# Layer 1 schedule of the hybrid trunk: vector-engine evacuation of projection tiles, RWKV post steps and the conformer layer-norm tail

A Trainium2 kernel in raw Bass, reviewed for correctness before it was run.

## The reference

~~~python
import jax, jax.numpy as jnp
from jax import lax
import numpy as np
D_MODEL = 1024
BATCH = 1
SEQ = 512
DEPTH = 2
RMS_EPS = 1e-6
LN_EPS = 1e-5
N_EVEN = (DEPTH + 1) // 2
N_ODD = DEPTH // 2
GLA_WIDTH = D_MODEL // 2
GLA_HEADS = 4
GLA_DK = GLA_WIDTH // 2 // GLA_HEADS
GLA_DV = GLA_WIDTH // GLA_HEADS
GLA_KEY = GLA_HEADS * GLA_DK
GLA_GATE_RANK = 16
GLA_TAU = 16.0
GLA_CHUNK = 64
SGU_WIDTH = D_MODEL - GLA_WIDTH
SGU_GROUPS = 4
SGU_GROUP_DIM = SGU_WIDTH // SGU_GROUPS
SGU_CHUNK = 128
EVEN_SPLITS = (GLA_KEY, GLA_KEY, GLA_WIDTH, GLA_WIDTH, GLA_GATE_RANK, SGU_WIDTH, SGU_WIDTH)
EVEN_IN = sum(EVEN_SPLITS)
RWKV_WIDTH = D_MODEL // 2
RWKV_HEAD = 64
RWKV_HEADS = RWKV_WIDTH // RWKV_HEAD
RWKV_DECAY_RANK = 32
RWKV_AAA_RANK = 32
RWKV_GATE_RANK = 96
RWKV_GN_EPS = 64e-5
RWKV_SPLITS = (RWKV_WIDTH, RWKV_WIDTH, RWKV_WIDTH, RWKV_DECAY_RANK, RWKV_AAA_RANK, RWKV_GATE_RANK)
RWKV_IN = sum(RWKV_SPLITS)
CONV_WIDTH = D_MODEL - RWKV_WIDTH
CONV_KERNEL = 31
ODD_IN = RWKV_IN + 2 * CONV_WIDTH
D_FF = 4 * D_MODEL
kernel_name = "hybrid_gla_sgu_rwkv7_conformer_trunk"
def _split(h, sizes):
    idx = [int(i) for i in np.cumsum(sizes)[:-1]]
    return jnp.split(h, idx, axis=-1)
def _rmsnorm(x, g):
    xf = x.astype(jnp.float32)
    y = xf * lax.rsqrt(jnp.mean(xf * xf, axis=-1, keepdims=True) + RMS_EPS)
    return (y * g.astype(jnp.float32)).astype(x.dtype)
def _layernorm(x, g, b, eps):
    mu = jnp.mean(x, axis=-1, keepdims=True)
    var = jnp.mean(jnp.square(x - mu), axis=-1, keepdims=True)
    return (x - mu) * lax.rsqrt(var + eps) * g.astype(jnp.float32) + b.astype(jnp.float32)
def _token_shift(x):
    return jnp.pad(x[:, :-1], ((0, 0), (1, 0), (0, 0)))
def _gla(q, k, v, g, alpha_lr, w_alpha2, b_alpha, gn_gain):
    B, T, _ = q.shape
    N = T // GLA_CHUNK
    log_a = jax.nn.log_sigmoid(alpha_lr @ w_alpha2.astype(jnp.float32) + b_alpha.astype(jnp.float32)) / GLA_TAU
    def heads(t, d):
        return t.reshape(B, N, GLA_CHUNK, GLA_HEADS, d).transpose(0, 3, 1, 2, 4)
    qh = heads(q, GLA_DK) * (GLA_DK ** -0.5)
    kh = heads(k, GLA_DK)
    vh = heads(v, GLA_DV)
    b = jnp.cumsum(heads(log_a, GLA_DK), axis=3)
    b_last = b[:, :, :, -1:, :]
    q_dec = qh * jnp.exp(b)
    k_dec = kh * jnp.exp(-b)
    k_state = kh * jnp.exp(b_last - b)
    mask = jnp.tril(jnp.ones((GLA_CHUNK, GLA_CHUNK), dtype=bool))
    att = jnp.where(mask, jnp.einsum('bhncd,bhnsd->bhncs', q_dec, k_dec), 0.0)
    o_intra = jnp.einsum('bhncs,bhnsv->bhncv', att, vh)
    def step(S, inp):
        qd, ks, vv, dl = inp
        o = jnp.einsum('bhcd,bhdv->bhcv', qd, S)
        S = S * dl[..., None] + jnp.einsum('bhcd,bhcv->bhdv', ks, vv)
        return S, o
    xs = (jnp.moveaxis(q_dec, 2, 0), jnp.moveaxis(k_state, 2, 0), jnp.moveaxis(vh, 2, 0),
          jnp.moveaxis(jnp.exp(b_last[:, :, :, 0, :]), 2, 0))
    S0 = jnp.zeros((B, GLA_HEADS, GLA_DK, GLA_DV), jnp.float32)
    _, o_inter = lax.scan(step, S0, xs)
    o = o_intra + jnp.moveaxis(o_inter, 0, 2)
    o = o * lax.rsqrt(jnp.mean(o * o, axis=-1, keepdims=True) + RMS_EPS)
    o = o.transpose(0, 2, 3, 1, 4).reshape(B, T, GLA_WIDTH) * gn_gain.astype(jnp.float32)
    return o * jax.nn.silu(g)
def _sgu(u, sv, ln_g, ln_b, w_s, b_s):
    B, T, _ = u.shape
    N = T // SGU_CHUNK
    u = jax.nn.gelu(u)
    sv = _layernorm(jax.nn.gelu(sv), ln_g, ln_b, LN_EPS)
    vh = sv.reshape(B, N, SGU_CHUNK, SGU_GROUPS, SGU_GROUP_DIM)
    mask = jnp.tril(jnp.ones((SGU_CHUNK, SGU_CHUNK), dtype=bool))
    w = jnp.where(mask[None], w_s.astype(jnp.float32), 0.0)
    s = jnp.einsum('gts,bnsgc->bntgc', w, vh) + b_s.astype(jnp.float32).T[:, :, None]
    return u * s.reshape(B, T, SGU_WIDTH)
def _rwkv7_scan(r, w, k, v, kk, a):
    B, T, H, N = r.shape
    def step(S, inp):
        r_t, w_t, k_t, v_t, kk_t, a_t = inp
        sa = -jnp.einsum('bhvk,bhk->bhv', S, kk_t)
        S = (S * w_t[:, :, None, :] + sa[..., None] * (kk_t * a_t)[:, :, None, :]
             + v_t[..., None] * k_t[:, :, None, :])
        return S, jnp.einsum('bhvk,bhk->bhv', S, r_t)
    xs = tuple(jnp.moveaxis(t, 1, 0) for t in (r, w, k, v, kk, a))
    _, y = lax.scan(step, jnp.zeros((B, H, N, N), jnp.float32), xs)
    return jnp.moveaxis(y, 0, 1)
def _rwkv7(h, mu, w0, w2, a0, a2, g2, k_k, k_a, r_k, gn_g, gn_b):
    B, T, _ = h.shape
    f32 = jnp.float32
    h = h + (_token_shift(h) - h) * mu.astype(f32)
    r, k, v, xw, xa, xg = _split(h, RWKV_SPLITS)
    wlog = -jax.nn.softplus(-(w0.astype(f32) + jnp.tanh(xw) @ w2.astype(f32))) - 0.5
    decay = jnp.exp(-jnp.exp(wlog))
    a = jax.nn.sigmoid(a0.astype(f32) + xa @ a2.astype(f32))
    g = jax.nn.sigmoid(xg) @ g2.astype(f32)
    hd = lambda t: t.reshape(B, T, RWKV_HEADS, RWKV_HEAD)
    kk = hd(k * k_k.astype(f32))
    kk = kk / jnp.maximum(jnp.sqrt(jnp.sum(kk * kk, axis=-1, keepdims=True)), 1e-12)
    k = k * (1.0 + (a - 1.0) * k_a.astype(f32))
    rh, kh, vh = hd(r), hd(k), hd(v)
    y = _rwkv7_scan(rh, hd(decay), kh, vh, kk, hd(a))
    mu_y = jnp.mean(y, axis=-1, keepdims=True)
    var_y = jnp.mean(jnp.square(y - mu_y), axis=-1, keepdims=True)
    y = ((y - mu_y) * lax.rsqrt(var_y + RWKV_GN_EPS)).reshape(B, T, RWKV_WIDTH)
    y = y * gn_g.astype(f32) + gn_b.astype(f32)
    bonus = jnp.sum(rh * kh * r_k.astype(f32), axis=-1, keepdims=True) * vh
    y = y + bonus.reshape(B, T, RWKV_WIDTH)
    return y * g
def _conformer_conv(h, conv_w, conv_b, ln_g, ln_b):
    a, gate = _split(h, (CONV_WIDTH, CONV_WIDTH))
    z = a * jax.nn.sigmoid(gate)
    z = jnp.pad(z, ((0, 0), (CONV_KERNEL - 1, 0), (0, 0)))
    y = lax.conv_general_dilated(z, conv_w.astype(jnp.float32)[:, None, :], window_strides=(1,),
                                 padding='VALID', dimension_numbers=('NWC', 'WIO', 'NWC'),
                                 feature_group_count=CONV_WIDTH)
    y = y + conv_b.astype(jnp.float32)
    return jax.nn.silu(_layernorm(y, ln_g, ln_b, LN_EPS))
def setup_inputs(seed: int = 0) -> dict:
    key = jax.random.key(seed)
    keys = jax.random.split(key, 40)
    f32 = jnp.float32
    D = D_MODEL
    def nrm(i, shape, scale):
        return scale * jax.random.normal(keys[i], shape, f32)
    def gain(i, shape):
        return 1.0 + nrm(i, shape, 0.05)
    w0_ramp = jnp.linspace(-6.5, -1.5, RWKV_WIDTH, dtype=f32)
    return {
        "x": nrm(0, (BATCH, SEQ, D), 1.0),
        "norm_mix": gain(1, (DEPTH, D)),
        "norm_ffn": gain(2, (DEPTH, D)),
        "w_up": nrm(3, (DEPTH, D, D_FF), D ** -0.5),
        "w_down": nrm(4, (DEPTH, D_FF, D), D_FF ** -0.5),
        "norm_final": gain(5, (D,)),
        "even_w_in": nrm(6, (N_EVEN, D, EVEN_IN), D ** -0.5),
        "even_w_out": nrm(7, (N_EVEN, D, D), D ** -0.5),
        "gla_w_alpha2": nrm(8, (N_EVEN, GLA_GATE_RANK, GLA_KEY), GLA_GATE_RANK ** -0.5),
        "gla_b_alpha": nrm(9, (N_EVEN, GLA_KEY), 0.5),
        "gla_norm": gain(10, (N_EVEN, GLA_WIDTH)),
        "sgu_ln_g": gain(11, (N_EVEN, SGU_WIDTH)),
        "sgu_ln_b": nrm(12, (N_EVEN, SGU_WIDTH), 0.02),
        "sgu_w": nrm(13, (N_EVEN, SGU_GROUPS, SGU_CHUNK, SGU_CHUNK), SGU_CHUNK ** -0.5),
        "sgu_b": gain(14, (N_EVEN, SGU_GROUPS, SGU_CHUNK)),
        "odd_w_in": nrm(15, (N_ODD, D, ODD_IN), D ** -0.5),
        "odd_w_out": nrm(16, (N_ODD, D, D), D ** -0.5),
        "rwkv_mu": jax.random.uniform(keys[17], (N_ODD, RWKV_IN), f32),
        "rwkv_w0": w0_ramp[None, :] + nrm(18, (N_ODD, RWKV_WIDTH), 0.1),
        "rwkv_w2": nrm(19, (N_ODD, RWKV_DECAY_RANK, RWKV_WIDTH), 0.5 * RWKV_DECAY_RANK ** -0.5),
        "rwkv_a0": nrm(20, (N_ODD, RWKV_WIDTH), 0.1),
        "rwkv_a2": nrm(21, (N_ODD, RWKV_AAA_RANK, RWKV_WIDTH), RWKV_AAA_RANK ** -0.5),
        "rwkv_g2": nrm(22, (N_ODD, RWKV_GATE_RANK, RWKV_WIDTH), RWKV_GATE_RANK ** -0.5),
        "rwkv_k_k": 0.85 + nrm(23, (N_ODD, RWKV_WIDTH), 0.05),
        "rwkv_k_a": gain(24, (N_ODD, RWKV_WIDTH)),
        "rwkv_r_k": nrm(25, (N_ODD, RWKV_HEADS, RWKV_HEAD), 0.1),
        "rwkv_gn_g": gain(26, (N_ODD, RWKV_WIDTH)),
        "rwkv_gn_b": nrm(27, (N_ODD, RWKV_WIDTH), 0.02),
        "conv_w": nrm(28, (N_ODD, CONV_KERNEL, CONV_WIDTH), CONV_KERNEL ** -0.5),
        "conv_b": nrm(29, (N_ODD, CONV_WIDTH), 0.02),
        "conv_ln_g": gain(30, (N_ODD, CONV_WIDTH)),
        "conv_ln_b": nrm(31, (N_ODD, CONV_WIDTH), 0.02),
    }
def reference(x, norm_mix, norm_ffn, w_up, w_down, norm_final, even_w_in, even_w_out,
              gla_w_alpha2, gla_b_alpha, gla_norm, sgu_ln_g, sgu_ln_b, sgu_w, sgu_b,
              odd_w_in, odd_w_out, rwkv_mu, rwkv_w0, rwkv_w2, rwkv_a0, rwkv_a2, rwkv_g2,
              rwkv_k_k, rwkv_k_a, rwkv_r_k, rwkv_gn_g, rwkv_gn_b, conv_w, conv_b,
              conv_ln_g, conv_ln_b):
    for layer in range(DEPTH):
        j = layer // 2
        h = _rmsnorm(x, norm_mix[layer])
        if layer % 2 == 0:
            p = (h @ even_w_in[j]).astype(jnp.float32)
            q, k, v, g, alr, u, sv = _split(p, EVEN_SPLITS)
            o_a = _gla(q, k, v, g, alr, gla_w_alpha2[j], gla_b_alpha[j], gla_norm[j])
            o_b = _sgu(u, sv, sgu_ln_g[j], sgu_ln_b[j], sgu_w[j], sgu_b[j])
            m = jnp.concatenate([o_a, o_b], axis=-1).astype(x.dtype)
            x = x + m @ even_w_out[j]
        else:
            p = (h @ odd_w_in[j]).astype(jnp.float32)
            o_c = _rwkv7(p[..., :RWKV_IN], rwkv_mu[j], rwkv_w0[j], rwkv_w2[j], rwkv_a0[j],
                         rwkv_a2[j], rwkv_g2[j], rwkv_k_k[j], rwkv_k_a[j], rwkv_r_k[j],
                         rwkv_gn_g[j], rwkv_gn_b[j])
            o_d = _conformer_conv(p[..., RWKV_IN:], conv_w[j], conv_b[j], conv_ln_g[j], conv_ln_b[j])
            m = jnp.concatenate([o_c, o_d], axis=-1).astype(x.dtype)
            x = x + m @ odd_w_out[j]
        f = jnp.square(jax.nn.relu(_rmsnorm(x, norm_ffn[layer]) @ w_up[layer]))
        x = x + f @ w_down[layer]
    return _rmsnorm(x, norm_final)
_drawn_inputs = setup_inputs
def setup_inputs(seed=0):
    import zlib
    import numpy as np
    out = dict(_drawn_inputs(seed))
    spreads = {}
    factors = {'sgu_ln_g': 3.541,
     'sgu_ln_b': 8.0,
     'sgu_b': 2.71,
     'rwkv_w2': 4.418,
     'rwkv_a0': 6.561,
     'rwkv_k_k': 2.903,
     'rwkv_k_a': 2.846,
     'rwkv_gn_g': 5.918,
     'rwkv_gn_b': 28.963,
     'conv_b': 5.826,
     'conv_ln_g': 3.725,
     'conv_ln_b': 8.0,
     'gla_norm': 3.428}
    for name, (base, spread) in spreads.items():
        noise = np.random.default_rng([zlib.crc32(name.encode()), seed]).standard_normal(out[name].shape)
        drawn = base * np.exp(spread * noise) if base else spread * noise
        out[name] = __import__('jax').numpy.asarray(drawn.astype(out[name].dtype))
    for name, factor in factors.items():
        out[name] = (out[name] * factor).astype(out[name].dtype)
    return out
~~~

## The kernel before

This version passed the check below.

Parts that the change does not touch are left out, as marked.

~~~python
import concourse.bass as bass
from concourse import mybir
from contextlib import ExitStack
import numpy as np
D = 1024
SEQ = 512
FF = 4 * D
P = 128
KD = D // P
TT = SEQ // P
GLA_CHUNK = 64
RW_CHUNK = 128
TAPS = 31
CT = 4
HALF_K = FF // 2 // P
EXP_HALF = float(np.exp(-0.5))
LEVELS = 7
MIX0 = [1, 4, 4, 2, 2, 4, 4, 4, 4, 4, 4]
MIX1 = [2] * 11
OUTP = [2] * 4
MLPC = ([2] * 8 + [1] * 8) * 2
TILES = MIX0 + OUTP + MLPC + MIX1 + OUTP + MLPC
CHUNKS = len(TILES)
ROWS = [0, 2, 4, 3, 14, 15, 5, 7, 6, 1, 16, 17, 8, 10, 9, 18, 19, 11, 13, 12, 20, 21]
FIRST_TILE = [sum(TILES[:n]) for n in range(CHUNKS + 1)]
# ... lines 26 to 30 left out
COLS = {}
# ... lines 32 to 36 left out
NCOL = sum(n for _, n in COLS.values())
MSRC, MCOLS = {}, {}
for _name, _n, _times in [("gla", 128, 2), ("score", 256, 2), ("reset64", 128, 4), ("reset128", 128, 4)] \
        + [(f"lvl{a}{lv}", 64, 4) for lv in range(LEVELS) for a in ("X", "XT")]:
    MSRC[_name] = (sum(n for _, n in MSRC.values()), _n)
    MCOLS[_name] = (sum(n for _, n in MCOLS.values()), _n * _times)
NSRC = sum(n for _, n in MSRC.values())
NMASK = sum(n for _, n in MCOLS.values())
def build(nc, xT_in, weights, cols_in, mats_in, masks_in, sgu_ln_in, sgu_w_in, alpha_w_in, low_w_in, out):
    f32, f32r, u8 = mybir.dt.float32, mybir.dt.float32r, mybir.dt.uint8
    ALU, ACT, AX = mybir.AluOpType, mybir.ActivationFunctionType, mybir.AxisListType
    MUL, ADD, SUB = ALU.mult, ALU.add, ALU.subtract
    ctx = ExitStack()
    with ctx:
        def tensors(stack):
            def sb(name, shape, dt=f32):
                return stack.enter_context(nc.sbuf_tensor(name, shape, dt))
# ... lines 54 to 67 left out
        IDENT, ONES, BLK = mats[:, 0, :], mats[:, 1, :], mats[:, 2, :]
        EPS_RMS, EPS_LN, EPS_GN, ONE = (eps[:, i:i + 1] for i in range(4))
# ... lines 70 to 91 left out
        with ExitStack() as own:
# ... lines 93 to 113 left out
            S = sb("S", [P, 8, 2, P])
# ... lines 115 to 123 left out
        with ExitStack() as own:
            sb = tensors(own)
            AR = sb("AR", [P, 2, TT, 2, P])
# ... lines 127 to 132 left out
            SC = sb("SC", [P, 8, 512])
            X = sb("X", [P, 8, P])
            XT = sb("XT", [P, 8, P])
            TX = sb("TX", [P, 8, P])
# ... lines 137 to 149 left out
            sgate = dsh
            cv = sb("cv", [P, CT, SEQ])
            ym = sb("ym", [P, CT, SEQ])
            y = sb("y", [P, SEQ])
            ysq = sb("ysq", [P, SEQ])
            G = sb("G", [P, P])
            U = sb("U", [P, P])
# ... lines 157 to 159 left out
            dec = sb("dec", [P, 2, TT])
            om_ka = sb("om_ka", [P, CT])
        ps = ctx.enter_context(nc.psum_tensor("ps", [P, 8, 512], f32))
        def bank(b, a=0, c=512):
# ... lines 164 to 167 left out
        def s(name):
            if name not in sems:
                sems[name] = ctx.enter_context(nc.semaphore(name))
# ... lines 171 to 178 left out
        SIDE_BY_SIDE = [FIRST_TILE[n] + t for n in (N_MLP0, N_MIX1, N_MLP1) for t in range(2)]
# ... lines 180 to 185 left out
        NORMS = ["norm_mix0", "norm_ffn0", "norm_mix1", "norm_ffn1", "norm_final"]
# ... lines 187 to 205 left out
        TOK = {"v": (v_tok, 1), "sv": (sv, 5), "u": (u_tok, 7), "g": (g_tok, 9)}
        def quarters(tiles):
            return [("slice", t, q) for t in tiles for q in range(4)]
        def taps_in(c, counts):
            ends = [sum(counts[:i + 1]) for i in range(len(counts))]
            return [[("taps", c, e - n, e)] if n else [] for n, e in zip(counts, ends)]
        ORDER1 = [("slice", t, q) for q in range(4) for t in (0, 2)] + quarters([4])[:2] + [("zw", 0)] \
            + quarters([4])[2:3] + [("za", 0), ("decay_v", 0, 0), ("ksq", 0)] \
            + [("decay", 0, 1), ("decay_v", 0, 1)] + quarters([4])[3:] + [("ks", 0), ("ks_v", 0), ("decay", 0, 2)] \
            + [("decay_v", 0, 2)] + quarters([3]) + [("dyn", 0, 0)] + quarters([14]) \
            + [("dyn", 0, 1)] + quarters([15])[:3] + [("bonus", 0), ("slice", 15, 3)]
        FILL = {0: [5, 7, 6, 1, 16, 17], 1: [8, 10, 9, 18, 19], 2: [11, 13, 12], 3: [20, 21]}
        SCORE_N = {0: [1] * 6, 1: [1] * 6, 2: [1, 1, 1, 1, 0, 1], 3: [2, 2, 1, 1, 1, 1]}
        LEVEL_N = {0: [1] * 6, 1: [1] * 6, 2: [1, 1, 1, 1, 0, 0], 3: [0] * 6}
        STATE_N = {0: [2, 1] * 4, 1: [1] * 8, 2: [1, 0, 1, 0, 1, 0, 0, 0], 3: [0] * 8}
        LEVEL_TAPS = {0: [5, 5, 2, 4, 1, 2, 3], 1: [5, 5, 2, 2, 1, 1, 3], 2: [5, 5, 2, 2, 1, 1, 3],
                      3: [1, 3, 5, 2, 5, 4, 5]}
        for c in range(CT):
            gaps = quarters(FILL[c])
            def fill(n):
                took = gaps[:n]
                del gaps[:n]
                return took
            left = TAPS - sum(LEVEL_TAPS[c])
            taps = taps_in(c, LEVEL_TAPS[c] + ([left, 0, 0, 0] if c == 3 else
                                               [0, left // 2, left - left // 2, 0]))
            mid, end, late = [[] for _ in range(LEVELS)], [[] for _ in range(LEVELS)], []
            if c:
                for i, lv in enumerate((1, 2, 3, 5)):
                    mid[lv] += [("post", c - 1, i)]
                    end[lv] += [("post_v", c - 1, i)]
            if c + 1 < CT:
                mid[1] += [("zw", c + 1)]
                mid[2] += [("za", c + 1)]
                end[2] += [("decay_v", c + 1, 0)]
                mid[3] += [("decay", c + 1, 1), ("ksq", c + 1)]
                end[3] += [("decay_v", c + 1, 1)]
                mid[4] += [("ks", c + 1), ("decay", c + 1, 2)]
                end[4] += [("ks_v", c + 1), ("decay_v", c + 1, 2)]
                end[5] += [("dyn", c + 1, 0)]
                late += [("dyn", c + 1, 1)]
            for i in range(6):
                ORDER1 += [("scores", c, i)] + fill(SCORE_N[c][i])
            ORDER1 += taps[0]
            for lv in range(1, LEVELS):
                ORDER1 += [("tx", c, lv, 0), ("tx", c, lv, 1)] + mid[lv] + fill(LEVEL_N[c][lv - 1])
                ORDER1 += [("dx", c, lv, 0), ("dx", c, lv, 1)] + end[lv] + taps[lv]
            for n in range(TT):
                ORDER1 += [("g", c, n)] + fill(STATE_N[c][2 * n]) + [("u", c, n)] + fill(STATE_N[c][2 * n + 1])
                ORDER1 += [("st", c, n)] + (late if n == 0 else [])
                if c + 1 < CT and n == (3 if c == 2 else 2):
                    ORDER1 += [("bonus", c + 1)]
                ORDER1 += taps[LEVELS + n]
                if c == CT - 1 and n < 3:
                    ORDER1 += [("m", n)]
                if c == CT - 1 and n >= 1:
                    ORDER1 += [("conv_ln", n - 1)]
            ORDER1 += [("ysb", c)]
        ORDER1 += [("post", CT - 1, 0), ("post_v", CT - 1, 0), ("out", 0, 0, 3), ("post", CT - 1, 1),
                   ("out", 1, 0, 3), ("post", CT - 1, 2), ("conv_ln", 3), ("m", 3), ("m", 4), ("m", 5), ("m", 6),
                   ("post_v", CT - 1, 2), ("post", CT - 1, 3), ("post_v", CT - 1, 3), ("m", 7)]
        ORDER1 += [("out", 0, 3, 7), ("out", 1, 3, 7), ("out", 0, 7, 8), ("out", 1, 7, 8)]
        M_TILES = [0, 1, 2, 4, 5, 6, 7, 3]
        POS1 = {t: i for i, t in enumerate(ROWS)}
        RKV = ["k", "v", "r"]
        def g1(t):
            return FIRST_TILE[N_MIX1] + POS1[t]
        order, pieces = [], []
        for step in ORDER1:
            order += [step] + pieces[:1]
            pieces = pieces[1:]
            if step[0] == "slice" and step[2] == 3 and POS1[step[1]] % 2 == 1:
                pieces += [("cut", N_MIX1 + POS1[step[1]] // 2 + 2, part) for part in range(4)]
        ORDER1 = order + pieces
        def mu_col(t):
            if t < 2:
                return col("mu_low", t)
            return col("mu_" + RKV[(t - 2) % 3], (t - 2) // 3)
        @block.sync
        def _(sp):
            for k in range(0, KD, 2):
                sp.dma_start(x[:, k, :], xT_in[:, k, :]).then_inc(s(f"x_loaded{k}"), 16)
            for n in range(2):
                sp.dma_start(w_raw[:, n, :], weights[n, :, :]).then_inc(s(f"raw_loaded{n}"), 16)
            sp.dma_start(masks_f[:, :], masks_in).then_inc(s("masks_loaded"), 16)
            sp.dma_start(low_w[:, :, :], low_w_in).then_inc(s("low_w_loaded"), 16)
            sp.wait_ge(s("lo_done"), 1)
            sp.dma_start(w_raw[:, 0, :], weights[2, :, :]).then_inc(s("raw_loaded0"), 16)
            sp.wait_ge(s("h_ready"), KD)
            sp.wait_ge(s("mask_bytes"), len(MSRC))
            sp.dma_start(alpha_w[:, :], alpha_w_in).then_inc(s("alpha_w_loaded"), 16)
            sp.dma_start(sgu_ln[:, :, :], sgu_ln_in).then_inc(s("sgu_ln_loaded"), 16)
# ... lines 298 to 322 left out
        def _(act):
# ... lines 324 to 341 left out
            def mlp(layer):
                n0 = N_MLP1 if layer else N_MLP0
                for half in range(2):
# ... lines 345 to 356 left out
                    with act.Fori(1 - half, 4) as i:
                        for j in range(2):
# ... lines 359 to 364 left out
                            else:
                                cut_hi_loop(nu + 3, i, 4)
                    last = layer == 1 and half == 1
                    with act.Fori(0, 3 if last else 4) as i:
                        for j in range(2):
# ... lines 370 to 437 left out
            def m_hi(kk, b, count, scale=1.0):
                act.wait_ge(s("mtr_done"), count)
                act.activation(h_hi[:, kk, :], bank(b), ACT.Copy, scale=scale).then_inc(s("m_hi_done"), 1)
            steps = {"alpha": alpha, "loga": loga, "logb": logb, "tok": tok, "k": lambda c: kq("k", c), "q": lambda c: kq("q", c),
                     "ktok": ktok_, "ln": ln, "gla_o": gla_o}
            for name, *a in ORDER0:
                if name in steps:
                    steps[name](*a)
            for i in range(4):
                m_hi(4 + i, 6 + i % 2, i + 1)
# ... lines 448 to 455 left out
            norm(2)
            def slice_(t, q):
                if q != 3:
                    return
# ... lines 460 to 477 left out
            def cut(n, part):
                if part == 0:
                    act.wait_ge(s(f"raw_loaded{n % 2}"), 16 * (n // 2 + 1))
                    act.wait_ge(s("gemm_done"), FIRST_TILE[n - 1])
                at = slice(512 * part, 512 * part + 512)
                i = act.activation(w_hi[:, n % 2, at], w_raw[:, n % 2, at], ACT.Copy)
                if part == 3:
# ... lines 485 to 490 left out
            def za(c):
                act.wait_ge(s("za_done"), c + 1)
                act.activation(t_e[:, :], bank(6), ACT.Sigmoid, bias=col("a0", c)).then_inc(s("a_done"), 1)
            def decay(c, i):
                if i == 1:
                    act.wait_ge(s("cum_step"), 2 * c + 1)
# ... lines 497 to 504 left out
            def ksq(c):
                act.wait_ge(*evacuated(g1(2 + 3 * c)))
                act.activation(t_f[:, :], kx[:, :], ACT.Square, scale=col("k_k", c)).then_inc(s("ksq_done"), 1)
            def ks(c):
                act.wait_ge(s("ksum_done"), c + 1)
                act.activation(t_f[:, :], bank(6), ACT.Sqrt).then_inc(s("knorm_done"), 1)
            def scores(c, i):
                if i == 0:
                    if c:
# ... lines 514 to 516 left out
                if i == 5:
                    for b, (dst, name) in enumerate(((vtok, "vtok_done"), (btok, "btok_done"), (ktok, "ktok1_done"))):
                        act.wait_ge(s("tok_tr"), 3 * c + b + 1)
                        act.activation(dst[:, :, :], bank((2, 7, 2)[b]).rearrange("p (t n) -> p t n", n=P), ACT.Copy)\
                           .then_inc(s(name), 1)
            def tx(c, lv, b):
                B = 1 << lv
                at = (c * 6 + lv - 1) * 2 + b
                act.wait_ge(s("tx_mm"), at + 1)
                act.activation(half_of(TX, b, B, 0), as2(bank(2 + b, 0, 256), B), ACT.Copy)\
# ... lines 527 to 533 left out
            def ysb(c):
                act.wait_ge(s("y_mm"), 4 * c + 4)
                if c:
                    act.wait_ge(s("ym_done"), c)
                act.activation(y[:, :], bank(7), ACT.Copy).then_inc(s("y_sb"), 1)
            def post(c, i):
                if i == 1:
                    act.wait_ge(s("yc_done"), c + 1)
                    act.activation(ysq[:, :], y[:, :], ACT.Square).then_inc(s("ysq_done"), 1)
                if i == 2:
                    act.wait_ge(s("yvar_mm"), c + 1)
                    act.activation(ysq[:, :], bank(7), ACT.Sqrt, bias=EPS_GN, scale=1.0 / 64).then_inc(s("ysd_done"), 1)
                if i == 3:
                    act.wait_ge(s("yn_done"), c + 1)
                    act.activation(y[:, :], y[:, :], ACT.Identity, bias=col("gn_b", c), scale=col("gn_g", c))\
                       .then_inc(s("yg_done"), 1)
            def conv_ln(i):
                if i == 1:
                    for c in range(CT):
                        act.wait_ge(s("cc_done"), c + 1)
                        act.activation((t_a, t_b, t_d, t_e)[c][:, :], cv[:, c, :], ACT.Square).then_inc(s("csq_done"), 1)
                if i == 2:
                    act.wait_ge(s("cvar_mm"), CT)
                    act.activation(t_c[:, :], bank(5), ACT.Sqrt, bias=EPS_LN, scale=1.0 / 512).then_inc(s("csd_done"), 1)
                if i == 3:
                    for c in range(CT):
                        act.wait_ge(s("cn_done"), c + 1)
                        act.activation(cv[:, c, :], cv[:, c, :], ACT.Silu, bias=col("ln_b", c), scale=col("ln_g", c))\
                           .then_inc(s("cs_done"), 1)
            def m(i):
                k = M_TILES[i]
                act.wait_ge(s("gemm_done"), FIRST_TILE[N_OUT1])
                if k < CT:
                    act.wait_ge(s("ym_done"), k + 1)
                else:
                    act.wait_ge(s("cs_done"), k - CT + 1)
                act.activation(h_hi[:, k, :], ym[:, k, :] if k < CT else cv[:, k - CT, :], ACT.Copy)\
                   .then_inc(s("m_hi_done"), 1)
            steps = {"slice": slice_, "cut": cut, "zw": zw, "za": za, "decay": decay, "ksq": ksq, "ks": ks,
                     "scores": scores, "tx": tx, "g": g_, "u": u_, "ysb": ysb, "post": post, "conv_ln": conv_ln,
                     "m": m}
            for name, *a in ORDER1:
                if name in steps:
                    steps[name](*a)
            for n in range(N_OUT1, N_MLP1):
                if n == N_MLP1 - 1:
                    load_sqrt(3)
                cut_hi(n + 2)
            norm(3)
# ... lines 583 to 585 left out
        def _(pe):
# ... lines 587 to 589 left out
            def tile(g, slot, t, ks, hi, lo, i=0, per=0, q=None, wait_k=None):
                K = len(ks)
                lot = range(K) if q is None else range(q * K // 4, (q + 1) * K // 4)
                for k in lot:
                    if wait_k is not None:
                        pe.wait_ge(*wait_k(k))
                    for m, (w, r) in enumerate(cuts(slot, t * K + k, k, hi[:, k, :], lo[:, k, :])):
                        if k == 0 and m == 0:
                            if not isinstance(i, int):
                                pe.wait_ge(s(f"gemm_evac{g % 2}"), per * i + g // 2)
                            elif g >= 2:
                                pe.wait_ge(*freed(g))
                        mm = pe.matmul(bank(gb(g) if isinstance(i, int) else g % 2), w, r, start=(k == 0 and m == 0), stop=(k == K - 1 and m == 2))
                if lot[-1] == K - 1:
                    mm.then_inc(s("gemm_done"), 1)
# ... lines 605 to 623 left out
            def mlp(layer):
                n0 = N_MLP1 if layer else N_MLP0
                m = 2 * layer + 1
                for half in range(2):
                    nu, nd = n0 + 16 * half, n0 + 16 * half + 8
                    gu, gd = FIRST_TILE[nu], FIRST_TILE[nd]
                    def first_up(wait_k):
                        pe.wait_ge(s("lo_done"), nu + 1)
                        for k in range(KD):
                            pe.wait_ge(*wait_k(k))
                            for t in range(2):
                                if k == 0:
                                    pe.wait_ge(*freed(gu + t))
                                for m_, (w, r) in enumerate(cuts(nu % 2, t * KD + k, k, h_hi[:, k, :], h_lo[:, k, :])):
                                    mm = pe.matmul(bank(gb(gu + t)), w, r, start=(k == 0 and m_ == 0),
                                                   stop=(k == KD - 1 and m_ == 2))
                                if k == KD - 1:
                                    mm.then_inc(s("gemm_done"), 1)
# ... lines 642 to 656 left out
                    for j in range(2):
                        pe.wait_ge(s("lo_done"), nd + j + 1)
                        pe.wait_ge(s("relu_done"), relus - 1 + j)
                        for k in range(HALF_K):
                            if j == 0:
                                pe.wait_ge(*evacuated(gd - HALF_K + k))
                            for m_, (w, r) in enumerate(cuts((nd + j) % 2, k, k, f_hi[:, k, :], f_lo[:, k, :])):
                                mm = pe.matmul(bank((gd + j) % 2), w, r, start=(k == 0 and m_ == 0),
                                               stop=(k == HALF_K - 1 and m_ == 2))
                        mm.then_inc(s("gemm_done"), 1)
                    with pe.Fori(1, 4) as i:
# ... lines 668 to 670 left out
            def out_proj(n0, n1, ready):
                for n in range(n0, n1):
                    pe.wait_ge(s("lo_done"), n + 1)
                    for t in range(2):
                        tile(FIRST_TILE[n] + t, n % 2, t, range(KD), h_hi, h_lo,
                             wait_k=ready if n == n0 and t == 0 else None)
            pe.wait_ge(s("mats_loaded"), 16)
            stat(0)
# ... lines 679 to 687 left out
            def tok(kind, half, t):
# ... lines 689 to 694 left out
                for k in range(KD):
                    hh, hl = h_hi[:, k, t * P:t * P + P], h_lo[:, k, t * P:t * P + P]
                    wh, wl = w_hi[:, n % 2, k * 256:k * 256 + 256], w_lo[:, n % 2, k * 256:k * 256 + 256]
                    for m, (a, b) in enumerate(((hh, wh), (hh, wl), (hl, wh))):
                        mm = pe.matmul(bank(g % 2, 0, 256), a, b, start=(k == 0 and m == 0), stop=(k == KD - 1 and m == 2))
                mm.then_inc(s("gemm_done"), 1)
            def kq(n, c):
# ... lines 702 to 712 left out
            def att_(t):
# ... lines 714 to 716 left out
                for h in range(4):
                    r = slice(64 * (h % 2), 64 * (h % 2) + 64)
                    at = P * (h // 2)
                    mm = pe.matmul(bank(6 + h % 2, at, at + P), k_dec[r, h // 2, t * P:t * P + P],
                                   q_dec[r, h // 2, t * P:t * P + P], start=True, stop=True)
                mm.then_inc(s("att_mm"), 1)
            def kv(n):
                pe.wait_ge(s("ktok_done"), n // 4 + 1)
                pe.wait_ge(s("eend_done"), 2)
                if n >= 2:
                    pe.wait_ge(s("S_done"), 2 * (n - 1))
                r = slice(64 * (n % 2), 64 * (n % 2) + 64)
                for c in range(2):
                    for h2 in range(2):
# ... lines 731 to 734 left out
            def gla_o(t):
# ... lines 736 to 744 left out
                for h in range(4):
                    hr = slice(64 * (h % 2), 64 * (h % 2) + 64)
                    at, ah = P * (h // 2), 256 * (h % 2) + P * (h // 2)
                    for e in range(2):
# ... lines 749 to 765 left out
            def m_tr(src, i, b, count):
                for t in range(TT):
                    mm = pe.transpose(bank(b, P * t, P * t + P), src[:, t, P * i:P * i + P], IDENT)
                mm.then_inc(s("mtr_done"), 1)
            steps = {"alpha": alpha, "loga": loga, "tok": tok, "k": lambda c: kq(3, c), "q": lambda c: kq(4, c),
                     "ktok": ktok_, "att": att_, "kv": kv, "gla_o": gla_o, "sgu": sgu}
            for name, *a in ORDER0:
                if name in steps:
                    steps[name](*a)
            for i in range(4):
                pe.wait_ge(s("ob_done"), 16)
# ... lines 777 to 788 left out
            stat(2)
            def slice_(t, q):
                g = g1(t)
                at = g - FIRST_TILE[N_MIX1]
# ... lines 793 to 804 left out
            def za(c):
                pe.wait_ge(s("sw_done"), c + 1)
                pe.matmul(bank(6), low_w[32:64, 0, c * P:c * P + P], low0[32:64, :], start=True, stop=True)\
                  .then_inc(s("za_done"), 1)
            def ks(c):
                pe.wait_ge(s("ksq_done"), c + 1)
                pe.wait_ge(s("a_done"), c + 1)
                pe.matmul(bank(6), BLK, t_f[:, :], start=True, stop=True).then_inc(s("ksum_done"), 1)
            def bonus(c):
                pe.wait_ge(s("rk_done"), c + 1)
                pe.wait_ge(s("knorm_done"), c + 1)
                pe.matmul(bank(6), BLK, rx[:, :], start=True, stop=True).then_inc(s("bonus_mm"), 1)
            def scores(c, i):
                pe.wait_ge(s("rt_done"), c + 1)
                for yy in range(2 * i, 2 * i + 2) if i < 4 else ():
# ... lines 820 to 848 left out
            def tx(c, lv, b):
                B = 1 << lv
# ... lines 851 to 853 left out
                else:
                    pe.wait_ge(s("xt_upd"), (6 * c + lv - 2) * 2 + b + 1)
                for yy in range(4 * b, 4 * b + 4):
                    mm = pe.matmul(as2(bank(2 + b, 64 * (yy % 4), 64 * (yy % 4) + 64), B), SC[:, yy, 0:P], half_of_one(X, yy, B, 0),
                                   start=True, stop=True)
                mm.then_inc(s("tx_mm"), 1)
            def dx(c, lv, b):
                B = 1 << lv
                pe.wait_ge(s("tx_done"), (6 * c + lv - 1) * 2 + b + 1)
                for yy in range(4 * b, 4 * b + 4):
                    if lv < LEVELS - 1:
# ... lines 865 to 885 left out
            def u_(c, n):
# ... lines 887 to 890 left out
                mm.then_inc(s("u_mm"), 1)
            def st(c, n):
                pe.wait_ge(s("u_done"), 4 * c + n + 1)
                if c and n == 0:
# ... lines 895 to 908 left out
                mm.then_inc(s("y_mm"), 1)
            def post(c, i):
                if i == 0:
                    pe.wait_ge(s("y_sb"), c + 1)
# ... lines 913 to 918 left out
                if i == 3:
                    pe.wait_ge(s("low_act"), 2)
                    pe.wait_ge(s("ysd_done"), c + 1)
                    pe.matmul(bank(7), low_w[0:96, 1, c * P:c * P + P], low1[0:96, :], start=True, stop=True)\
                      .then_inc(s("gate_mm"), 1)
            def conv_ln(i):
                if i == 0:
                    for c in range(CT):
# ... lines 927 to 946 left out
            steps = {"slice": slice_, "zw": zw, "za": za, "ks": ks, "bonus": bonus, "scores": scores, "tx": tx,
                     "dx": dx, "g": g_, "u": u_, "st": st, "post": post, "conv_ln": conv_ln, "out": out_}
            for name, *a in ORDER1:
                if name in steps:
                    steps[name](*a)
            out_proj(N_OUT1 + 1, N_MLP1, None)
            stat(3)
# ... lines 954 to 956 left out
        def _(dve):
            tt, stt, ts = dve.tensor_tensor, dve.scalar_tensor_tensor, dve.tensor_scalar
            F = lambda ap: ap.bitcast(f32)
# ... lines 960 to 994 left out
            def mlp(layer):
                n0 = N_MLP1 if layer else N_MLP0
                m = 2 * layer + 2
                for half in range(2):
# ... lines 999 to 1035 left out
                    if half == 1:
                        add(3, 0)
                        add_squares(3, 0)
                        add(3, 1)
            for i, v in enumerate((1e-6, 1e-5, 64e-5, 1.0)):
                k_ = dve.memset(eps[:, i:i + 1], v)
            k_.then_inc(s("consts_set"), 1)
# ... lines 1043 to 1137 left out
            def gla_n(t):
# ... lines 1139 to 1142 left out
                for h in range(4):
                    at = slice(P * h, P * h + P)
                    ho = 2 * (h % 2) + h // 2
                    stt(g_tok[:, t, at], v_tok[:, t, P * ho:P * ho + P], o_rs[:, t, ho:ho + 1], g_tok[:, t, at], MUL, MUL)\
                        .then_inc(s("og_done"), 1)
            def sgu(t):
# ... lines 1149 to 1151 left out
                for gg in range(4):
                    at = slice(P * gg, P * gg + P)
                    stt(u_tok[:, t, at], bank(3 - t % 2, P * gg, P * gg + P), col("sgu_b", gg), u_tok[:, t, at],
                        ADD, MUL).then_inc(s("ob_done"), 1)
            steps = {"loga": loga, "k": k_, "q": q_, "att": att_, "kv": kv, "ln": ln, "gla_o": gla_o,
                     "gla_n": gla_n, "sgu": sgu}
            for name, *a in ORDER0:
                if name in steps:
                    steps[name](*a)
            for i in range(4):
                dve.wait_ge(s("m_hi_done"), i + 1)
                tt(h_lo[:, 4 + i, :], bank(6 + i % 2), F(h_hi[:, 4 + i, :]), SUB).then_inc(s("m_lo_done"), 1)
            for i in range(4):
                dve.wait_ge(s("m_hi_done"), 5 + i)
                stt(h_lo[:, i, :], bank(2 + i % 2), col("gla_norm", i), F(h_hi[:, i, :]), MUL, SUB)\
                    .then_inc(s("m_lo_done"), 1)
            residual(N_OUT0, 1)
            norm(1)
            mlp(0)
            norm(2)
            dve.wait_ge(s("h_ready"), 3 * KD)
            dve.memset(psh[:, :, 0:1], 0.0).then_inc(s("zeroed"), 1)
            dve.memset(SC[:, :, :], 0.0).then_inc(s("zeroed"), 1)
            dve.memset(TX[:, :, :], 0.0).then_inc(s("zeroed"), 1)
            dve.memset(zpad[:, 0:TAPS - 1], 0.0).then_inc(s("zeroed"), 1)
            ts(om_ka[:, :], cols[:, COLS["k_a"][0]:COLS["k_a"][0] + 4], -1.0, 1.0, MUL, ADD).then_inc(s("zeroed"), 1)
            def slice_(t, q):
                if q != 3:
                    return
                g = g1(t)
                if t < 14:
                    i = [u for u in ROWS if u < 14].index(t)
                    dve.wait_ge(s("psh_done"), i + 1)
                    dve.wait_ge(*evacuated(g - 1))
                    tt(dsh[:, :], psh[:, i % 2, 0:SEQ], bank(gb(g)), SUB).then_inc(s("dsh_done"), 1)
                    if t < 2:
                        dst = (low0, low1)[t]
                    else:
                        c = (t - 2) // 3
                        kind = RKV[(t - 2) % 3]
                        dst = {"k": kx, "v": vT, "r": rx}[kind]
                        if c and kind == "k":
                            dve.wait_ge(s("k2_done"), c)
                        if c and kind == "v":
                            dve.wait_ge(s("bonus_done"), c)
                            dve.wait_ge(s("tok_tr"), 3 * c)
                        if c and kind == "r":
                            dve.wait_ge(s("bonus_mm"), c)
                    dve.wait_ge(s("dsh_done"), i + 1)
                    stt(dst[:, :], dsh[:, :], mu_col(t), bank(gb(g)), MUL, ADD).then_inc(s(f"gemm_evac{g % 2}"), 1)
                elif t % 2 == 1:
                    c = (t - 15) // 2
                    dve.wait_ge(*evacuated(g - 1))
# ... lines 1205 to 1208 left out
                    tt(zpad[:, TAPS - 1:], sgate[:, :], bank(g % 2), MUL).then_inc(s(f"gemm_evac{g % 2}"), 1)
            def decay(c, i):
                if i == 0:
                    dve.wait_ge(s("sw_done"), c + 1)
# ... lines 1213 to 1224 left out
                if i == 2:
                    dve.wait_ge(s("ep_done"), c + 1)
                    tt(dec[:, c % 2, 0:3], t_d[:, 127:SEQ - P:P], emid[:, c % 2, 1:4], MUL).then_inc(s("dec_done"), 1)
            def ks(c):
                dve.wait_ge(s("knorm_done"), c + 1)
                ts(t_f[:, :], t_f[:, :], 1e-12, None, ALU.max).then_inc(s("kn_step"), 1)
# ... lines 1231 to 1233 left out
                stt(t_f[:, :], kx[:, :], col("k_k", c), t_f[:, :], MUL, MUL).then_inc(s("kk_done"), 1)
            def dyn(c, part):
                ar = AR[:, c % 2, :, :, :]
                n3 = lambda ap: ap.rearrange("p (n t) -> p n t", t=P)
# ... lines 1238 to 1252 left out
                if part == 1:
# ... lines 1254 to 1260 left out
                    stt(rx[:, :], rx[:, :], col("r_k", c), t_e[:, :], MUL, MUL).then_inc(s("rk_done"), 1)
            def bonus(c):
                dve.wait_ge(s("bonus_mm"), c + 1)
                dve.wait_ge(*evacuated(g1(3 + 3 * c)))
                tt(ym[:, c, :], vT[:, :], bank(6), MUL).then_inc(s("bonus_done"), 1)
            def scores(c, i):
                if i == 0:
                    if c:
# ... lines 1269 to 1286 left out
            def dx(c, lv, b):
                B = 1 << lv
                at = (6 * c + lv - 1) * 2 + b
                dve.wait_ge(s("dx_mm"), at + 1)
                if lv < LEVELS - 1:
                    dve.copy_predicated(half_of(X, b, B, 0), as2(mask(f"lvlX{lv}", 0, 256), B),
                                        as2(bank(4 + b, 0, 256), B))
                dve.copy_predicated(half_of(XT, b, B, 1), as2(mask(f"lvlXT{lv}", 0, 256), B),
                                    as2(bank(4 + b, 256, 512), B)).then_inc(s("xt_upd"), 1)
            def st(c, n):
                if n == TT - 1:
                    return
# ... lines 1299 to 1313 left out
                stt(Sp[:, :], bank(2, 256, 320), dec[:, c % 2, n:n + 1], Sd[:, :], MUL, ADD).then_inc(s("Sp_done"), 1)
            def post(c, i):
                if i == 0:
                    dve.wait_ge(s("ymean_mm"), c + 1)
# ... lines 1318 to 1324 left out
                    dve.wait_ge(s("yg_done"), c + 1)
                    dve.wait_ge(s("bonus_done"), c + 1)
                    tt(y[:, :], y[:, :], ym[:, c, :], ADD).then_inc(s("yb_done"), 1)
                    dve.wait_ge(s("yb_done"), c + 1)
                    dve.wait_ge(s("gate_mm"), c + 1)
                    tt(ym[:, c, :], y[:, :], bank(7), MUL).then_inc(s("ym_done"), 1)
            def taps(c, a, b):
                for j in range(a, b):
                    if j == 0:
                        dve.wait_ge(*evacuated(g1(15 + 2 * c)))
                        ts(cv[:, c, :], zpad[:, 0:SEQ], col("conv_w", TAPS * c), col("conv_b", c), MUL, ADD)\
                            .then_inc(s("tap_done"), 1)
                    else:
                        dve.wait_ge(s("tap_done"), TAPS * c + j)
                        stt(cv[:, c, :], zpad[:, j:j + SEQ], col("conv_w", TAPS * c + j), cv[:, c, :], MUL, ADD)\
                            .then_inc(s("tap_done"), 1)
            def conv_ln(i):
                if i == 1:
                    dve.wait_ge(s("cmean_mm"), 1)
                    for c in range(CT):
                        stt(cv[:, c, :], bank(4), -1.0 / 512, cv[:, c, :], MUL, ADD).then_inc(s("cc_done"), 1)
                if i == 3:
                    dve.wait_ge(s("csd_done"), 1)
                    dve.reciprocal(t_c[:, :], t_c[:, :]).then_inc(s("crs_done"), 1)
                    dve.wait_ge(s("crs_done"), 1)
                    for c in range(CT):
                        tt(cv[:, c, :], cv[:, c, :], t_c[:, :], MUL).then_inc(s("cn_done"), 1)
            def m(i):
                k = M_TILES[i]
                dve.wait_ge(s("m_hi_done"), KD + i + 1)
                src = ym[:, k, :] if k < CT else cv[:, k - CT, :]
                tt(h_lo[:, k, :], src, F(h_hi[:, k, :]), SUB).then_inc(s("m_lo_done"), 1)
            steps = {"slice": slice_, "decay_v": decay, "ks_v": ks, "dyn": dyn, "bonus": bonus, "scores": scores,
                     "dx": dx, "st": st, "post_v": post, "taps": taps, "conv_ln": conv_ln, "m": m}
            for name, *a in ORDER1:
                if name in steps:
                    steps[name](*a)
            residual(N_OUT1, 3)
            norm(3)
            mlp(1)
            norm(4)
def _both(w, a, b):
    t = np.stack([w[:, a], w[:, b]])
    return t.reshape(2, KD, P, P).transpose(2, 0, 1, 3).reshape(P, 2048)
def _tok(w, c0):
    return w[:, c0:c0 + 256].reshape(KD, P, 256).transpose(1, 0, 2).reshape(P, 2048)
def _down(w, half, d):
    r = HALF_K * P
    return w[half * r:(half + 1) * r, d * P:d * P + P].reshape(HALF_K, P, P).transpose(1, 0, 2).reshape(P, 2048)
def _weights(i):
    R = lambda c: list(range(c, c + P))
    e, o = i["even_w_in"][0], i["odd_w_in"][0]
    out = []
    alr = list(range(1536, 1552)) * 8
    out.append(_both(e, alr, alr))
    out += [_tok(e, 512), _tok(e, 768), _both(e, R(256), R(384)), _both(e, R(0), R(128))]
    out += [_tok(e, 2064), _tok(e, 2320), _tok(e, 1552), _tok(e, 1808), _tok(e, 1024), _tok(e, 1280)]
# ... lines 1382 to 1389 left out
    tiles = {0: xw + xw, 1: xg + xg[:32]}
    for c in range(CT):
        tiles[2 + 3 * c] = R(512 + P * c)
        tiles[3 + 3 * c] = R(1024 + P * c)
# ... lines 1394 to 1399 left out
def _cols(i):
# ... lines 1401 to 1417 left out
    put("conv_b", v(i["conv_b"][0])), put("ln_g", v(i["conv_ln_g"][0])), put("ln_b", v(i["conv_ln_b"][0]))
    put("conv_w", i["conv_w"][0].reshape(TAPS, CT, P).transpose(2, 1, 0).reshape(P, CT * TAPS))
    return c
def _masks():
# ... lines 1422 to 1430 left out
    for lv in range(LEVELS):
        B = 1 << lv
        pair = (np.arange(64) // B)[None, :]
        put(f"lvlX{lv}", (p // (2 * B) == pair) & (p % (2 * B) >= B))
        put(f"lvlXT{lv}", (p // (2 * B) == pair) & (p % (2 * B) < B))
    return m
def kernel(**inputs):
# ... lines 1438 to 1450 left out
    args = [nc.dram_tensor("in_" + k, a.shape, mybir.dt.from_np(a.dtype), kind="ExternalInput").ap()
            for k, a in arrays.items()]
    args.append(nc.dram_tensor("outT", (P, KD, SEQ), mybir.dt.float32, kind="ExternalOutput").ap())
# ... lines 1454 to 1457 left out
~~~

## The change

The change takes vector-engine evacuation of the layer 1 projection tiles off the critical path of the RWKV level and state chain. Evacuation becomes its own step, `evac_v`, held until after the next second-half `dx` or the next `st`, and issued at once where no such step is near. The last post step of the previous channel group moves from level 5 to level 6. The closing conformer layer norm is split into reciprocal, scaling and SiLU steps so that they interleave with the last group's post steps.

~~~diff
--- before.py
+++ after.py
@@ -230,9 +230,9 @@
             taps = taps_in(c, LEVEL_TAPS[c] + ([left, 0, 0, 0] if c == 3 else
                                                [0, left // 2, left - left // 2, 0]))
             mid, end, late = [[] for _ in range(LEVELS)], [[] for _ in range(LEVELS)], []
             if c:
-                for i, lv in enumerate((1, 2, 3, 5)):
+                for i, lv in enumerate((1, 2, 3, 6)):
                     mid[lv] += [("post", c - 1, i)]
                     end[lv] += [("post_v", c - 1, i)]
             if c + 1 < CT:
                 mid[1] += [("zw", c + 1)]
@@ -260,17 +260,28 @@
                     ORDER1 += [("m", n)]
                 if c == CT - 1 and n >= 1:
                     ORDER1 += [("conv_ln", n - 1)]
             ORDER1 += [("ysb", c)]
-        ORDER1 += [("post", CT - 1, 0), ("post_v", CT - 1, 0), ("out", 0, 0, 3), ("post", CT - 1, 1),
-                   ("out", 1, 0, 3), ("post", CT - 1, 2), ("conv_ln", 3), ("m", 3), ("m", 4), ("m", 5), ("m", 6),
-                   ("post_v", CT - 1, 2), ("post", CT - 1, 3), ("post_v", CT - 1, 3), ("m", 7)]
+        ORDER1 += [("conv_ln", 3), ("post", CT - 1, 0), ("post_v", CT - 1, 0), ("conv_ln", 4), ("post", CT - 1, 1),
+                   ("out", 0, 0, 3), ("post", CT - 1, 2), ("out", 1, 0, 3), ("conv_ln", 5), ("post_v", CT - 1, 2),
+                   ("post", CT - 1, 3), ("post_v", CT - 1, 3), ("m", 3), ("m", 4), ("m", 5), ("m", 6), ("m", 7)]
         ORDER1 += [("out", 0, 3, 7), ("out", 1, 3, 7), ("out", 0, 7, 8), ("out", 1, 7, 8)]
         M_TILES = [0, 1, 2, 4, 5, 6, 7, 3]
         POS1 = {t: i for i, t in enumerate(ROWS)}
         RKV = ["k", "v", "r"]
         def g1(t):
             return FIRST_TILE[N_MIX1] + POS1[t]
+        order, held = [], []
+        for at, step in enumerate(ORDER1):
+            order += [step]
+            if step[0] == "slice" and step[2] == 3 and (step[1] < 14 or step[1] % 2):
+                held += [("evac_v", step[1])]
+            near = [other[0] for other in ORDER1[at + 1:at + 5]]
+            if held and (step[0] == "st" or (step[0] == "dx" and step[3] == 1)
+                         or not ("dx" in near or "st" in near or "u" in near)):
+                order += held
+                held = []
+        ORDER1 = order
         order, pieces = [], []
         for step in ORDER1:
             order += [step] + pieces[:1]
             pieces = pieces[1:]
@@ -554,9 +565,9 @@
                         act.activation((t_a, t_b, t_d, t_e)[c][:, :], cv[:, c, :], ACT.Square).then_inc(s("csq_done"), 1)
                 if i == 2:
                     act.wait_ge(s("cvar_mm"), CT)
                     act.activation(t_c[:, :], bank(5), ACT.Sqrt, bias=EPS_LN, scale=1.0 / 512).then_inc(s("csd_done"), 1)
-                if i == 3:
+                if i == 5:
                     for c in range(CT):
                         act.wait_ge(s("cn_done"), c + 1)
                         act.activation(cv[:, c, :], cv[:, c, :], ACT.Silu, bias=col("ln_b", c), scale=col("ln_g", c))\
                            .then_inc(s("cs_done"), 1)
@@ -1174,11 +1185,9 @@
             dve.memset(SC[:, :, :], 0.0).then_inc(s("zeroed"), 1)
             dve.memset(TX[:, :, :], 0.0).then_inc(s("zeroed"), 1)
             dve.memset(zpad[:, 0:TAPS - 1], 0.0).then_inc(s("zeroed"), 1)
             ts(om_ka[:, :], cols[:, COLS["k_a"][0]:COLS["k_a"][0] + 4], -1.0, 1.0, MUL, ADD).then_inc(s("zeroed"), 1)
-            def slice_(t, q):
-                if q != 3:
-                    return
+            def evac(t):
                 g = g1(t)
                 if t < 14:
                     i = [u for u in ROWS if u < 14].index(t)
                     dve.wait_ge(s("psh_done"), i + 1)
@@ -1345,17 +1354,18 @@
                         stt(cv[:, c, :], bank(4), -1.0 / 512, cv[:, c, :], MUL, ADD).then_inc(s("cc_done"), 1)
                 if i == 3:
                     dve.wait_ge(s("csd_done"), 1)
                     dve.reciprocal(t_c[:, :], t_c[:, :]).then_inc(s("crs_done"), 1)
+                if i == 4:
                     dve.wait_ge(s("crs_done"), 1)
                     for c in range(CT):
                         tt(cv[:, c, :], cv[:, c, :], t_c[:, :], MUL).then_inc(s("cn_done"), 1)
             def m(i):
                 k = M_TILES[i]
                 dve.wait_ge(s("m_hi_done"), KD + i + 1)
                 src = ym[:, k, :] if k < CT else cv[:, k - CT, :]
                 tt(h_lo[:, k, :], src, F(h_hi[:, k, :]), SUB).then_inc(s("m_lo_done"), 1)
-            steps = {"slice": slice_, "decay_v": decay, "ks_v": ks, "dyn": dyn, "bonus": bonus, "scores": scores,
+            steps = {"evac_v": evac, "decay_v": decay, "ks_v": ks, "dyn": dyn, "bonus": bonus, "scores": scores,
                      "dx": dx, "st": st, "post_v": post, "taps": taps, "conv_ln": conv_ln, "m": m}
             for name, *a in ORDER1:
                 if name in steps:
                     steps[name](*a)
~~~

## The check

The check is the build for the chip, then a run in the instruction-level simulator with its race detector on. The run must end, and the outputs must be finite and agree with the reference within bounds. The ways it can end:

A. it passes
B. a data race: two accesses to the same memory (SBUF, PSUM or DRAM) that nothing orders, a PSUM bank conflict among them
C. a semaphore race: a wait that different increments can meet, or an increment or clear that is not ordered with a wait and can change what the wait sees
D. deadlock or hang: instructions wait on each other for ever, whether the build finds the cycle, the simulator stops, or the run times out
E. NaN or inf turns up in an output or on the way
F. wrong values: finite, but they differ from the reference by more than the check allows
G. a read of memory that was never written or still holds another tile's data, or an access out of bounds
H. the build refuses the kernel: no space, an operand or instruction that the hardware rules do not allow, or a check of the builder such as low-precision accumulation
I. the chip stops the program with an error

## The review, before the run

ScalarE, PE and VectorE each walk `ORDER1` in order. The schedule is free of deadlock if every wait names a producer that is earlier in `ORDER1`. Moving DVE evacuation later can break that, so each `evac_v` was placed by hand.

**Where evacuations land**
- Prologue tiles, 5, 8, 11 and 21: no `dx`, `st` or `u` in the next four steps, so they flush at once. Tile 21 therefore stays ahead of `("taps", 3, 0, 1)`, which waits for it.
- Tile 7: after `dx(0,2,1)`. Tile 6: after `dx(0,6,1)`. Tile 10: after `dx(1,2,1)`. Tile 9: after `dx(1,6,1)`. Tile 13: after `dx(2,3,1)`.
- Tile 1: after `st(0,1)`. Tile 17: after `st(0,3)`. Tile 19: after `st(1,3)`. Tile 12: after `st(2,2)`.

**PSUM reuse on PE.** Assuming `freed(g)` means tile g-2 was evacuated, every first quarter is covered. `slice(6,0)` needs 5, `slice(1,0)` needs 7, `slice(16,0)` needs 6, `slice(17,0)` needs 1, `slice(19,0)` needs 9 and `slice(21,0)` needs 12. Each producer is earlier. Safe.

**Consumers of kx, rx, vT and zpad.** `ksq(1)` at level 3 follows evac 5. `dyn(1,1)`, after `st(0,0)`, follows evac 7. `bonus(3)`, after `st(2,3)`, follows evac 12. Taps of groups 1 and 2 follow evacs 17 and 19. The WAR waits (`k2_done`, `bonus_done`, `tok_tr`, `bonus_mm`) are unchanged and only easier to meet. Safe.

**dsh shared with sgate.** The gate tiles 16, 18 and 20 complete after evacs 1, 9 and 12. Safe.

**post at level 6.** Level 6 exists, and `yn_done`, `ysd_done` and `low_act` come earlier. `post_v(c-1,3)` now follows the last `dx`, so bank 7 reuse in PE `st` must rest on an explicit wait. The guard `if c and n == 0:` suggests one, though its body is left out.

**Tail.** ACT `conv_ln(2)` gives `csd_done`, DVE 3 gives `crs_done`, DVE 4 gives four `cn_done`, and ACT 5 gives `cs_done`. `m(3)` to `m(7)` come afterwards, so `m_hi_done` keeps its order. `post_v(3,1)` was absent before too. Safe, with the same arithmetic.

**cut pieces.** They still follow the slice that completes the tile they wait for. Safe.

**Least trusted place: tile 1 on ACT.** Tile 1 is the low-rank gate input. Some ACT step must apply the sigmoid to `low1` after the DVE `stt` wrote it and raise `low_act` to 2, which PE `post` waits for. The ACT table has no separate step for that. `za`, `ksq`, `ks`, `ysb` and `post` are shown and do not contain it. The body of ACT `slice_` is left out, but it is long enough to hold the shifted copy, the gate sigmoid and the `t < 2` activation. That is its natural home, behind a wait for the same tile's evacuation.

Formerly that was harmless, since DVE evacuated at the same step. The new order is `g(0,1)`, `slice(1,3)`, `slice(16,0)`, `u(0,1)`, `slice(16,1)`, `st(0,1)`, `evac_v(1)`. If ACT waits inside `slice(1,3)`, this cycle closes:
- ACT cannot reach `u_(0,1)`, so `u_done` stays at 1.
- PE `st(0,1)` waits on `pe.wait_ge(s("u_done"), 4 * c + n + 1)`, which is 2.
- DVE `st(0,1)` waits for that PE product, and `evac_v(1)` comes after it on DVE.

Tile 0 escapes because its evacuation flushes at once. Nothing in the holding rule exempts tile 1: it tests only `step[1] < 14 or step[1] % 2`. If the sigmoid instead hangs on a later tile, the schedule closes cleanly. No shown line settles which, and the absence of a dedicated step favours the blocking form.

Chances: A 0.40, B 0.05, C 0.02, D 0.48, E 0.01, F 0.02, G 0.01, H 0.01, I 0.00.

Forecast: D.

## The result

The version deadlocked.

~~~text
DeadlockException: Deadlock detected!
simulate(): machine quiescent with 42 timeline(s) still parked — deadlock:
  core 0 I-135: parked on SemWait { wait: SyncWait { sync_type: semaphore, id: 118, ant_name: Some("hi_done"), wait_mode: sem_ge_reg, wait_value: None, wait_reg: Some("Pool_tmp_132") }, receive_overhead_ns: 35 }
  core 0 I-136: parked on DeviceAcquire { device: Engine { engine: Pool, component: WAIT_STAGE }, role: OTHER, parts: DeviceParts { mask: 65535, mode: 0 } }
  core 0 I-3987: parked on DeviceAcquire { device: Engine { engine: PE, component: WAIT_STAGE }, role: OTHER, parts: DeviceParts { mask: 65535, mode: 0 } }
  core 0 I-3987: parked on SemWait { wait: SyncWait { sync_type: semaphore, id: 184, ant_name: Some("u_done"), wait_mode: sem_ge_imm, wait_value: Some(2), wait_reg: None }, receive_overhead_ns: 29 }
  core 0 I-3988: parked on DeviceAcquire { device: Engine { engine: PE, component: WAIT_STAGE }, role: OTHER, parts: DeviceParts { mask: 65535, mode: 0 } }
  core 0 I-3989: parked on DeviceAcquire { device: Engine { engine: PE, component: WAIT_STAGE }, role: OTHER, parts: DeviceParts { mask: 65535, mode: 0 } }
  core 0 I-3990: parked on DeviceAcquire { device: Engine { engine: PE, component: WAIT_STAGE }, role: OTHER, parts: DeviceParts { mask: 65535, mode: 0 } }
  core 0 I-3991: parked on DeviceAcquire { device: Engine { engine: PE, component: WAIT_STAGE }, role: OTHER, parts: DeviceParts { mask: 65535, mode: 0 } }
  core 0 I-3992: parked on DeviceAcquire { device: Engine { engine: PE, component: WAIT_STAGE }, role: OTHER, parts: DeviceParts { mask: 65535, mode: 0 } }
  core 0 I-3993: parked on DeviceAcquire { device: Engine { engine: PE, component: WAIT_STAGE }, role: OTHER, parts: DeviceParts { mask: 65535, mode: 0 } }
  core 0 I-3994: parked on DeviceAcquire { device: Engine { engine: PE, component: WAIT_STAGE }, role: OTHER, parts: DeviceParts { mask: 65535, mode: 0 } }
  core 0 I-3995: parked on DeviceAcquire { device: Engine { engine: PE, component: ISSUE_QUEUE }, role: OTHER, parts: DeviceParts { mask: 65535, mode: 0 } }
  core 0 I-674: parked on SemWait { wait: SyncWait { sync_type: semaphore, id: 131, ant_name: Some("gemm_evac0"), wait_mode: sem_ge_imm, wait_value: Some(52), wait_reg: None }, receive_overhead_ns: 8 }
  core 0 I-676: parked on DeviceAcquire { device: Engine { engine: Activation, component: WAIT_STAGE }, role: OTHER, parts: DeviceParts { mask: 65535, mode: 0 } }
[cut]
~~~

## The repair

A later version passed the same check. Against the failing version:

~~~diff
--- before.py
+++ after.py
@@ -269,21 +269,19 @@
         POS1 = {t: i for i, t in enumerate(ROWS)}
         RKV = ["k", "v", "r"]
         def g1(t):
             return FIRST_TILE[N_MIX1] + POS1[t]
         order, held = [], []
         for at, step in enumerate(ORDER1):
             order += [step]
             if step[0] == "slice" and step[2] == 3 and (step[1] < 14 or step[1] % 2):
                 held += [("evac_v", step[1])]
-            near = [other[0] for other in ORDER1[at + 1:at + 5]]
-            if held and (step[0] == "st" or (step[0] == "dx" and step[3] == 1)
-                         or not ("dx" in near or "st" in near or "u" in near)):
+            if held and "dx" not in [other[0] for other in ORDER1[at + 1:at + 4]]:
                 order += held
                 held = []
         ORDER1 = order
         order, pieces = [], []
         for step in ORDER1:
             order += [step] + pieces[:1]
             pieces = pieces[1:]
             if step[0] == "slice" and step[2] == 3 and POS1[step[1]] % 2 == 1:
                 pieces += [("cut", N_MIX1 + POS1[step[1]] // 2 + 2, part) for part in range(4)]
~~~

## Why

**The fault.** The change moved VectorE's evacuation of projection tiles out of the `slice` step and into a held step `evac_v`. The hold releases only on `step[0] == "st" or (step[0] == "dx" and step[3] == 1)`, or when none of `dx`, `st`, `u` is among the next four steps. For tile 1 this puts the evacuation behind a step that cannot run without it.

**Where tile 1 falls.** `FILL[0]` is `[5, 7, 6, 1, 16, 17]`. The score and level phases of group 0 use twelve quarters, that is tiles 5, 7 and 6. `STATE_N[0]` is `[2, 1] * 4`. The order around the second state step is therefore `g(0,1)`, `slice(1,3)`, `slice(16,0)`, `u(0,1)`, `slice(16,1)`, `st(0,1)`. The four steps after `slice(1,3)` contain `u` and `st`, so the entry is held. It is released after `st(0,1)`.

**Matching the message.** The tiles before layer 1's mix number 37 + 8 + 48 = 93. `POS1[1]` is 9, so tile 1 has g = 102 and increments `gemm_evac0`. With one increment per even tile, as the wait value `per * i + g // 2` implies, its own is number 102 // 2 + 1 = 52. I-674 is parked on `gemm_evac0` at 52, and the parked I-676 wants the Activation wait stage. PE's I-3987 is parked on `u_done` at 2. `pe.wait_ge(s("u_done"), 4 * c + n + 1)` gives 2 for `st(0,1)`.

**The cycle, in code order:**
- ScalarE waits for tile 1's evacuation, at `slice(1,3)` by the best reading. Its `u(0,1)` comes later, so `u_done` stays below 2.
- PE has passed `slice(1,3)` and `slice(16,1)`. It stands at `st(0,1)` and waits for `u_done`.
- VectorE reaches `st(0,1)` before `evac_v(1)`. Its `st` ends by reading `bank(2, 256, 320)`, so it needs PE's product from `st(0,1)`.
- The evacuation ScalarE waits for therefore never runs.

In the earlier version VectorE evacuated inside `slice(1,3)`, ahead of its `st(0,1)`, so no cycle existed.

**The repair.** The release condition becomes `"dx" not in [other[0] for other in ORDER1[at + 1:at + 4]]`. After `slice(1,3)` the next three steps are `slice(16,0)`, `u(0,1)` and `slice(16,1)`, so `evac_v(1)` follows at once. It precedes `st(0,1)` on VectorE, which breaks the cycle. This is a cure: the order of work changes and no wait is dropped.

Holding across `dx` remains in the version that passed, and the shown code gives a reason why it closes no such cycle. The `tx` steps of a level stand before that level's `fill` in `ORDER1`. ScalarE's contribution to the `dx` products, `tx_done`, is thus issued before any wait in the filled `slice`. The `u` step has the opposite position: it follows the first `fill` of each state step.

The other edits have nothing to do with the deadlock. The move of `post` to level 6, the split of `conv_ln` and the reordered tail all stand unchanged in the version that passed.

**Not settled.** The ScalarE line holding the wait, the ScalarE body of `u`, and the exact wait in VectorE's `st` are left out. The report is cut before any line that shows VectorE. The value 52 identifies the tile, not the source line. Pool's wait on `hi_done` fits a bystander: ScalarE's pending `cut` pieces come after `slice(1,3)`.

## On a chip

The same order would hang a chip. Each engine runs its own instruction stream and meets the others only through semaphores, and the Trainium skill, "Debugging Trainium Hangs", names an unsatisfiable set of semaphore waits as a cause of hangs, ending in an execution timeout. This rests on that page and the code's order; no chip run is shown.

## The review in hindsight

The review was right in letter and in cause. The deciding step was to ask which engine other than PE needs tile 1's evacuation. From the fact that tile 1 is the low-rank gate input, it inferred a likely ScalarE wait inside `slice(1,3)`. It then placed three engines in order: ScalarE before `u(0,1)`, PE at `st(0,1)` wanting `u_done` of 2, VectorE with `evac_v(1)` behind `st(0,1)`. The run shows a wait for `u_done` to reach 2, and one for `gemm_evac0` to reach 52, which is tile 1's own increment.

It kept 0.40 on passing because the ScalarE body was left out, and said so plainly. That is a fair reserve. Its placements of the other held tiles agree with a recount of `FILL`, `SCORE_N`, `LEVEL_N` and `STATE_N`.

One thing could have sharpened it. The review listed evacuations held past `dx` and past `st` side by side. It did not observe that ScalarE's `tx` precedes a level's filled slice while `u` follows the first fill of a state step, which makes holding past `st` from that first fill the riskier kind.

## What to carry to other kernels

When one engine's half of a step is moved later in a shared schedule, list every engine that waits for that half, not only the one that reuses the buffer. For each step it is moved behind, check whether that step needs work that a waiting engine issues after its wait. Here postponing past `dx` was safe because ScalarE's share was already issued; postponing tile 1 past `st` closed a loop through `u`. Convert the semaphore value in a deadlock report back to a tile number before looking for the cycle.
